# A change to a kernel

A Trainium2 kernel in raw Bass. Each change is traced through the code before it is run; then its result is given, and at the end why.

## The inputs

From the reference program:

~~~python
D_MODEL = 2048
BATCH = 1
SEQ = 256
DEPTH = 1
CHUNK = 64
Q_BLOCK = 128
FOX_HEADS = 8
FOX_HEAD_DIM = 128
DIFF_HEADS = 8
DIFF_QK_DIM = 64
DIFF_HEAD_DIM = 2 * DIFF_QK_DIM
ROPE_DIM = DIFF_QK_DIM // 4
ROPE_THETA = 500000.0
D_FF = 5504
CONV_WIDTH = 3
EPS = 1e-6
NEG_INF = -1e30
FOX_W = FOX_HEADS * FOX_HEAD_DIM
DIFF_W = DIFF_HEADS * DIFF_HEAD_DIM
MIX_W = FOX_W + DIFF_W
IN_COLS = 3 * FOX_W + FOX_HEADS + 3 * DIFF_W
kernel_name = "hybrid_fox_diffattn_convffn"
_drawn_inputs = setup_inputs
def setup_inputs(seed: int = 0) -> dict:
    key = jax.random.key(seed)
    ks = jax.random.split(key, 20)
    f32 = jnp.float32
    nrm = lambda k, shape, s: jax.random.normal(k, shape, f32) * s
    gain = lambda k, shape: 1.0 + 0.02 * jax.random.normal(k, shape, f32)
    return {
        "x": jax.random.normal(ks[0], (BATCH, SEQ, D_MODEL), f32),
        "norm1_g": gain(ks[1], (DEPTH, D_MODEL)),
        "w_in": nrm(ks[2], (DEPTH, D_MODEL, IN_COLS), D_MODEL ** -0.5),
        "b_forget": 3.0 + 0.5 * jax.random.normal(ks[3], (DEPTH, FOX_HEADS), f32),
        "fox_q_g": gain(ks[4], (DEPTH, FOX_HEAD_DIM)),
        "fox_k_g": gain(ks[5], (DEPTH, FOX_HEAD_DIM)),
        "diff_q_g": gain(ks[6], (DEPTH, DIFF_QK_DIM)),
        "diff_k_g": gain(ks[7], (DEPTH, DIFF_QK_DIM)),
        "lam_q1": nrm(ks[8], (DEPTH, DIFF_QK_DIM), 0.1),
        "lam_k1": nrm(ks[9], (DEPTH, DIFF_QK_DIM), 0.1),
        "lam_q2": nrm(ks[10], (DEPTH, DIFF_QK_DIM), 0.1),
        "lam_k2": nrm(ks[11], (DEPTH, DIFF_QK_DIM), 0.1),
        "diff_subln_g": gain(ks[12], (DEPTH, DIFF_HEAD_DIM)),
        "w_out": nrm(ks[13], (DEPTH, MIX_W, D_MODEL), MIX_W ** -0.5),
        "norm2_g": gain(ks[14], (DEPTH, D_MODEL)),
        "w_up": nrm(ks[15], (DEPTH, D_MODEL, 2 * D_FF), D_MODEL ** -0.5),
        "conv_w": nrm(ks[16], (DEPTH, CONV_WIDTH, 2 * D_FF), CONV_WIDTH ** -0.5),
        "conv_b": nrm(ks[17], (DEPTH, 2 * D_FF), 0.02),
        "w_down": nrm(ks[18], (DEPTH, D_FF, D_MODEL), D_FF ** -0.5),
    }
def setup_inputs(seed=0):
    import zlib
    import numpy as np
    out = dict(_drawn_inputs(seed))
    spreads = {}
    factors = {'norm1_g': 2.754,
     'fox_q_g': 8.0,
     'fox_k_g': 8.0,
     'diff_q_g': 4.749,
     'diff_k_g': 5.14,
     'lam_k1': 8.0,
     'lam_q2': 8.0,
     'diff_subln_g': 5.8,
     'norm2_g': 4.179,
     'conv_b': 4.385}
    for name, (base, spread) in spreads.items():
        noise = np.random.default_rng([zlib.crc32(name.encode()), seed]).standard_normal(out[name].shape)
        drawn = base * np.exp(spread * noise) if base else spread * noise
        out[name] = __import__('jax').numpy.asarray(drawn.astype(out[name].dtype))
    for name, factor in factors.items():
        out[name] = (out[name] * factor).astype(out[name].dtype)
    return out
~~~

## The kernel

This version passes the check below. Parts that the changes do not touch are left out, as marked.

~~~python
from contextlib import ExitStack
import numpy as np
import concourse.bass as bass
from concourse import mybir
F32 = mybir.dt.float32
F32R = mybir.dt.float32r
ALU = mybir.AluOpType
ACT = mybir.ActivationFunctionType
AX_X = mybir.AxisListType.X
P = 128
S, D, F = 256, 2048, 5504
H = 8
HD = 128
HEADS = 2 * H
M = S // P
KT = D // P
FT = F // P
QKV = 3 * HD
CHUNK, ROPE_HALF, DQK = 64, 8, 64
EPS = 1e-6
NEG = -1e30
LAMBDA_INIT = 0.2
RING = 4
PW = 1024
W0 = 2 * (QKV + H)
W1 = 2 * QKV
WARM_UP = 11
XW = 2 * S
IN_PIECES = 8 * HEADS
OUT_PIECES, UP_PIECES, DOWN_PIECES = KT * KT // 8, 2 * FT * KT // 8, FT * KT // 8
OUT0 = IN_PIECES
UP0 = OUT0 + OUT_PIECES
DOWN0 = UP0 + UP_PIECES
ALL_PIECES = DOWN0 + DOWN_PIECES
OCTET = 8
SROW = P + S
TW = 8 * 4 * ROPE_HALF
C_TRIG, C_ID, C_DM, C_FM, C_END = np.cumsum([0, 8 * ROPE_HALF, P, SROW, SROW]).tolist()
C_EARLY = C_DM + P
R_DG, R_BF, R_LAM, R_FG, R_END = np.cumsum([0, 8 * 2 * ROPE_HALF // 2, M * H, 4 * DQK, 2 * HD]).tolist()
V_G1, V_G2, V_SG, V_DQ, V_DK, V_CW, V_END = np.cumsum([0, KT, KT, 1, 1, 1, 8 * FT]).tolist()
B_T, B_S, B_O = 4, 5, 7
OUT_BANKS = [0, 1, 6, 3] + [4, 5, 0, 1] * 3
PAIR = [(h, b) for b in range(3) for h in (0, 1)] + [(0, 3)] + [(h, c - h) for c in range(4, 8) for h in (0, 1)] + [(1, 7)]
X_BEFORE = (2, 4, 5, 6, 8, 10, 12)
PAIR_END0 = PAIR.index((0, 7)) + 1
FOX_AT = dict(turn=2, scores=3, probs=5, values=6)
FOX1_AT = dict(turn=2, scores=3, probs=6, values=7)
DIFF_AT = dict(turn=2, scores=3, probs=6, values=7)
TRAIL_AT = dict(sums=1, norm=2, turn=4, hi=5, lo=6)
FORGET_AT = dict(scale=0, logits=0, exp=1, log=2, turn=3)
OUT_AT = dict(turn=1, scores=2, probs=4, values=5)
def hybrid_layer_kernel(nc, xT_d, w0_d, win_d, wrest_d, const_d, row_d, vec_d, out_d):
    c_d = nc.dram_tensor("c_scratch", (H, S), F32, kind="Internal").ap()
    with ExitStack() as ctx:
        def sb(name, cols, dt=F32, parts=P, stack=ctx):
            return stack.enter_context(nc.sbuf_tensor(name, [parts, cols], dt))
        def sem(name):
            return ctx.enter_context(nc.semaphore(name))
        ps = ctx.enter_context(nc.psum_tensor("ps", [P, 8 * 512], F32))
        raw = sb("raw", RING * PW)
        w_hi = sb("w_hi", RING * PW, F32R)
        w_lo = sb("w_lo", RING * PW, F32R)
        xT = sb("xT", KT * S)
        xs = sb("xs", KT * 2 * S, F32R)
        vec = sb("vec", V_END)
        r2bc = sb("r2bc", S)
        sqt = sb("sqt", 2 * S)
        accx = sb("accx", S)
        ones_mean = sb("ones_mean", P)
        lo_t = sb("lo_t", 2 * S)
        s_t = sb("s_t", 2 * S)
        u_t = sb("u_t", 2 * (S + 2))
        y2_t = sb("y2_t", 2 * S)
        y1_t = sb("y1_t", 2 * S)
        silu_t = sb("silu_t", S)
        a_t = sb("a_t", S)
        xu = sb("xu", 2 * S)
        ms2 = y2_t[:, S:2 * S]
        with ExitStack() as att:
            def sa(name, cols, dt=F32, parts=P):
                return sb(name, cols, dt, parts, att)
            mixed = sa("mixed", KT * 2 * S, F32R)
            hbias = sa("hbias", SROW)
            const = sa("const", C_END)
            row = sa("row", R_END)
# ... lines 87 to 112 left out
            s_sb = sa("s_sb", 2 * SROW)
            pd = sa("pd", SROW)
            pT = sa("pT", SROW)
            osq = sa("osq", S)
            on = sa("on", S)
            qkT = sa("qkT", 512)
        a_s = sb("a_s", FT * 2 * S, F32R)
        x_landed = [sem(f"x_landed{c}") for c in range(8)]
        raw_landed = [sem(f"raw_landed{s}") for s in range(RING)]
        vec_landed, conv_landed, const_landed = sem("vec_landed"), sem("conv_landed"), sem("const_landed")
        row_landed = sem("row_landed")
        c_stored, cbc_landed, cq_landed = sem("c_stored"), sem("cbc_landed"), sem("cq_landed")
        ones_set, pad_set = sem("ones_set"), sem("pad_set")
# ... lines 126 to 134 left out
        hi_ready, split_done, piece_used = sem("hi_ready"), sem("split_done"), sem("piece_used")
# ... lines 136 to 148 left out
        head_bias, z_raw = sem("head_bias"), sem("z_raw")
        xu_done, x1_done, x1hi_done, x1sq_done = sem("xu_done"), sem("x1_done"), sem("x1hi_done"), sem("x1sq_done")
        x1sum_done, h2_ready, rms2_mm, r2_ready = sem("x1sum_done"), sem("h2_ready"), sem("rms2_mm"), sem("r2_ready")
        g_lo, g_sum, g_u, g_y2, g_y1, g_y, g_silu = [sem(f"g_{n}") for n in ("lo", "sum", "u", "y2", "y1", "y", "silu")]
        v_lo, v_sum, v_u, v_y2, v_y1, v_y = [sem(f"v_{n}") for n in ("lo", "sum", "u", "y2", "y1", "y")]
        a_done, a_hi, a_lo = sem("a_done"), sem("a_hi"), sem("a_lo")
        lo_summed, tile_summed = sem("lo_summed"), sem("tile_summed")
        ou_done, o_done, stored = sem("ou_done"), sem("o_done"), sem("stored")
        def bank(b, lo=0, n=512):
            return ps[:, b * 512 + lo:b * 512 + lo + n]
        def f32(ap):
            return ap.bitcast(F32)
        def slot(t, s, n=PW, at=0):
            return t[:, s * PW + at:s * PW + at + n]
        def tile(t, i, n=S, width=S, at=0):
            return t[:, bass.ds(i * width + at, n)]
        def weave(ap):
            return ap.rearrange("p (k q) -> p q k", k=2)
        def part(t, h):
            return t.rearrange("p (k h j) -> p h k j", k=2, h=2)[:, h]
        def by_half(ap):
            return ap.rearrange("p (k j) -> p k j", k=2)
        def by_parity(ap):
            return ap.rearrange("p (j k) -> p k j", k=2)
        ident = const[:, C_ID:C_ID + P]
        block = ctx.enter_context(nc.Block())
        @block.sync
        def _(sp):
            def load_x(b):
                sp.dma_start(xT[:, b * XW:(b + 1) * XW], xT_d[:, b * XW:(b + 1) * XW]).then_inc(x_landed[b], 16)
            half = W0 // 2
            sp.dma_start(vec[:, 0:V_CW], vec_d[:, 0:V_CW]).then_inc(vec_landed, 16)
            load_x(0)
            sp.dma_start(raw[:, 0:half], w0_d[0][:, 0:half]).then_inc(w_first, 16)
            sp.dma_start(raw[:, half:W0], w0_d[0][:, half:W0]).then_inc(raw_landed[0], 16)
            for g, (h, b) in enumerate(PAIR):
                if g in X_BEFORE:
                    load_x(X_BEFORE.index(g) + 1)
                if g >= RING:
                    sp.wait_ge(split_done, g - RING + 1)
                if g and h == 0:
                    sp.dma_start(slot(raw, g % RING, W0), w0_d[b]).then_inc(raw_landed[g % RING], 16)
                if h == 1:
                    sp.dma_start(slot(raw, g % RING, W1), win_d[b * P:(b + 1) * P, :]).then_inc(raw_landed[g % RING], 16)
                if g == 9:
                    sp.dma_start(row[:, 0:R_FG], row_d[0:1, 0:R_FG].partition_broadcast(P)).then_inc(row_landed, 16)
            def in_pieces(i):
                for b in range(RING):
                    sp.wait_ge(split_done, i * RING + (b - RING + 1))
                    sp.dma_start(slot(raw, b, W1), win_d[bass.ds(i * (RING * P) + (b - 8) * P, P), :]
                                 ).then_inc(raw_landed[b], 16)
            sp.dma_start(const[:, 0:C_EARLY], const_d[:, 0:C_EARLY]).then_inc(const_landed, 16)
            with sp.Fori(4, 15) as i:
                in_pieces(i)
            sp.wait_ge(c_ready, 1)
            sp.dma_start(c_d, cT[:]).then_inc(c_stored, 16)
            sp.dma_start(row[:, R_FG:R_END], row_d[0:1, R_FG:R_END].partition_broadcast(P)).then_inc(fox_landed, 16)
            sp.dma_start(const[:, C_FM:C_FM + P], const_d[:, C_EARLY:C_EARLY + P]).then_inc(fox_landed, 16)
            in_pieces(15)
            in_pieces(16)
            sp.wait_ge(c_stored, 16)
            sp.dma_start(cbc[:], c_d.rearrange("h s -> (h s)").partition_broadcast(P)).then_inc(cbc_landed, 16)
            sp.dma_start(cq[:], c_d.rearrange("h (m p) -> p (h m)", p=P), allow_slow_non_contiguous=True
                         ).then_inc(cq_landed, 16)
            with sp.Fori(17, IN_PIECES // RING) as i:
                in_pieces(i)
            sp.dma_start(vec[:, V_CW:V_END], vec_d[:, V_CW:V_END]).then_inc(conv_landed, 16)
            with sp.Fori(IN_PIECES // RING, ALL_PIECES // RING) as i:
                for b in range(RING):
                    sp.wait_ge(split_done, i * RING + (b - RING + 1))
                    sp.dma_start(slot(raw, b), wrest_d[bass.ds(i * (RING * P) + (b - IN_PIECES) * P, P), :]
                                 ).then_inc(raw_landed[b], 16)
            for g in range(ALL_PIECES // RING * RING, ALL_PIECES):
                sp.wait_ge(split_done, g - RING + 1)
                sp.dma_start(slot(raw, g % RING), wrest_d[(g - IN_PIECES) * P:(g - IN_PIECES + 1) * P, :]
                             ).then_inc(raw_landed[g % RING], 16)
            for n in range(KT):
                sp.wait_ge(o_done, n + 1)
                sp.dma_start(out_d[n * P:(n + 1) * P, :], tile(xT, n)).then_inc(stored, 16)
            sp.wait_ge(stored, 16 * KT)
        @block.tensor
        def _(pe):
            def mm3_tokens(p, W, kt, s, k2):
                wh, wl = weave(slot(w_hi, s, W, k2 * W)), weave(slot(w_lo, s, W, k2 * W))
                for m in range(M):
                    o = bank(2 * p + m, 0, W)
                    xh = xs[:, kt * 2 * S + m * P:kt * 2 * S + (m + 1) * P]
                    xl = xs[:, kt * 2 * S + S + m * P:kt * 2 * S + S + (m + 1) * P]
                    pe.matmul(o, xh, wh, start=(kt == 0), stop=False, skip_group_check=True)
                    pe.matmul(o, xh, wl, start=False, stop=False, skip_group_check=True)
                    last = pe.matmul(o, xl, wh, start=False, stop=(kt == KT - 1), skip_group_check=True)
                return last
            def mm3_features(b, s, t, acts, start, stop):
                pe.matmul(bank(b), slot(w_hi, s, P, t * P), weave(acts), start=start, stop=False, skip_group_check=True)
                return pe.matmul(bank(b, S, S), slot(w_lo, s, P, t * P), part(acts, 0).rearrange("p k j -> p j k"),
                                 start=False, stop=stop, skip_group_check=True)
            def transposes(f, p, kind):
                pe.wait_ge(normed if kind == "fox" else rope_done, f)
                for i in range(2 * M):
                    qk, m = i // M, i % M
                    c = (p * M + m) * 2 * HD + qk * HD
                    last = pe.transpose(bank(B_T, i * P, P), qn[:, c:c + HD], ident)
                last.then_inc(tp_done, 1)
# ... lines 252 to 260 left out
            def prob_transposes(f, kind):
                pe.wait_ge(p_ready, f)
                src = s_sb if kind == "fox" else pd
                for i in range(3):
                    last = pe.transpose(bank(B_T, i * P, P), src[:, i * P:(i + 1) * P], ident)
                last.then_inc(pt_done, 1)
# ... lines 267 to 280 left out
            def out_transposes(f):
                pe.wait_ge(onorm_done, f)
                for m in range(M):
                    last = pe.transpose(bank(B_O, S + m * P, P), on[:, m * P:(m + 1) * P], ident)
                last.then_inc(oturn_done, 1)
            def forget_turn():
                pe.wait_ge(nlf_ready, 1)
                for m in range(M):
                    last = pe.transpose(ps[0:H, B_T * 512 + m * P:B_T * 512 + (m + 1) * P],
                                        z[:, 5 * M * H + m * H:5 * M * H + (m + 1) * H], ident)
                last.then_inc(c_turned, 1)
            def attention_steps(f, p, kind, b, at):
                if b == at["turn"]:
                    transposes(f, p, kind)
                if b == at["scores"]:
                    scores(f, kind)
                if b == at.get("probs"):
                    prob_transposes(f, kind)
                if b == at.get("values"):
                    values(f, p, kind)
            def projection(f, par, b):
                pe.wait_ge(split_done, f * 8 + (b + 1))
                if b == 0:
                    pe.wait_ge(evac_done, f * 4 - 4)
                for k2 in range(2):
                    last = mm3_tokens(par, QKV, 2 * b + k2, b % RING, k2)
                last.then_inc(piece_used, 1)
# ... lines 308 to 392 left out
            for n in range(4, KT):
                if n >= 6:
                    pe.wait_ge(x1_done, n - 5 if n < 8 else n - 3)
                for b in range(2):
                    g = 8 + 2 * (n - 4) + b
                    pe.wait_ge(split_done, OUT0 + g + 1)
                    for t in range(8):
                        kt = 8 * b + t
                        mxt = mixed[:, kt * 2 * S:(kt + 1) * 2 * S]
                        last = mm3_features(OUT_BANKS[n], g % RING, t, mxt, kt == 0, kt == KT - 1)
                    last.then_inc(piece_used, 1)
            def up_pair(i, first):
                for b in range(4):
                    pe.wait_ge(split_done, i * 4 + (UP0 + b + 1))
                    if b % 2 == 0 and not first:
                        pe.wait_ge(v_sum if b else g_sum, i)
                    for t in range(8):
                        kt = 8 * (b % 2) + t
                        if first and b < 2:
                            pe.wait_ge(h2_ready, kt + 1)
                        hs = xs[:, kt * 2 * S:(kt + 1) * 2 * S]
                        last = mm3_features(6 + b // 2, b, t, hs, kt == 0, kt == KT - 1)
                    last.then_inc(piece_used, 1)
                    if first and b == 1:
                        pe.wait_ge(x1sum_done, KT)
                        pe.matmul(bank(0, 0, S), ones_mean[:], accx[:, 0:S], start=True, stop=True,
                                  skip_group_check=True).then_inc(rms2_mm, 1)
            up_pair(0, True)
            with pe.Fori(1, FT) as i:
                up_pair(i, False)
            def down_piece(d, kt, s, edge=None):
                pe.wait_ge(split_done, d + (DOWN0 + 1))
                if edge == "start0":
                    pe.wait_ge(a_lo, FT - 2)
                    pe.wait_ge(r2_ready, 1)
                for n in range(OCTET):
                    if edge == "start0" and n == 6:
                        pe.wait_ge(g_sum, FT)
                        pe.wait_ge(v_sum, FT)
                    if edge == "start1":
                        pe.wait_ge(o_done, n + 1)
                    last = mm3_features(n, s, n, tile(a_s, kt, 2 * S, 2 * S),
                                        edge in ("start0", "start1"), False)
                    if edge == "lo" and n < OCTET - 1:
                        last.then_inc(lo_summed, 1)
                last.then_inc(piece_used, 1)
            def last_two(d, s, o):
                pe.wait_ge(split_done, DOWN0 + d + 2)
                for n in range(OCTET):
                    pe.wait_ge(ou_done, OCTET * o + n + 1)
                    for k in range(2):
                        kt = FT - 2 + k
                        a = a_s[:, kt * 2 * S:(kt + 1) * 2 * S]
                        ah, al = [part(a, h).rearrange("p k j -> p j k") for h in range(2)]
                        wh, wl = slot(w_hi, s + k, P, n * P), slot(w_lo, s + k, P, n * P)
                        pe.matmul(bank(n, 0, S), wh, ah, start=False, stop=False, skip_group_check=True)
                        pe.matmul(bank(n, 0, S), wh, al, start=False, stop=False, skip_group_check=True)
                        last = pe.matmul(bank(n, 0, S), wl, ah, start=False, stop=(k == 1), skip_group_check=True)
                    if n < OCTET - 1:
                        last.then_inc(tile_summed, 1)
                last.then_inc(piece_used, 2)
            for d in range(4):
                down_piece(d, d, d, "start0" if d == 0 else None)
            with pe.Fori(1, 10) as j:
                for b in range(4):
                    down_piece(j * 4 + b, j * 4 + b, b)
            down_piece(40, 40, 0, "lo")
            pe.wait_ge(a_lo, FT)
            last_two(41, 1, 0)
            down_piece(43, 0, 3, "start1")
            with pe.Fori(11, 20) as j:
                for b in range(4):
                    down_piece(j * 4 + b, j * 4 + (b - FT), b)
            for d in range(80, 84):
                down_piece(d, d - FT, d % RING, "lo" if d == 83 else None)
            last_two(84, 0, 1)
        @block.scalar
        def _(act):
            def split_hi(G, s, round_, w=PW, free=True):
                act.wait_ge(raw_landed[s], round_ * 16)
                if free:
                    act.wait_ge(piece_used, G - (RING - 1))
                act.activation(slot(w_hi, s, w), slot(raw, s, w), ACT.Copy).then_inc(hi_ready, 1)
            def x_hi(kt):
                if kt % 2 == 0:
                    act.wait_ge(x_landed[kt // 2], 16)
                act.activation(xs[:, kt * 2 * S:kt * 2 * S + S], xT[:, kt * S:(kt + 1) * S], ACT.Copy,
                               scale=vec[:, V_G1 + kt:V_G1 + kt + 1]).then_inc(xhi_ready, 1)
            def x_squares(b):
                for k in range(2):
                    if b:
                        act.wait_ge(xacc_done, 2 * b + k - 1)
                    act.activation(sqt[:, k * S:(k + 1) * S], xT[:, (2 * b + k) * S:(2 * b + k + 1) * S],
                                   ACT.Square).then_inc(xsq_done, 1)
            def evacuate(used, par, slot_, scale=True):
                act.wait_ge(piece_used, used)
                scales = [r1[:, m:m + 1] if scale else 1.0 for m in range(M)]
                for m in range(M):
# ... lines 491 to 495 left out
            def guess_rsqrt(y, x, x_ready, ln_done, guess, count):
                act.wait_ge(x_ready, count)
                act.activation(y, x, ACT.Ln).then_inc(ln_done, 1)
                act.wait_ge(ln_done, count)
                act.activation(y, y, ACT.Exp, scale=-0.5).then_inc(guess, 1)
            def copy_qkT(f, kind):
                act.wait_ge(tp_done, f)
                if kind == "fox":
                    act.activation(qkT[:], bank(B_T), ACT.Copy).then_inc(qkT_ready, 1)
                    return
                act.activation(qkT[:, 0:S], bank(B_T, 0, S), ACT.Copy, scale=qsc[:])
                act.activation(qkT[:, S:2 * S], bank(B_T, S, S), ACT.Copy).then_inc(qkT_ready, 1)
# ... lines 508 to 532 left out
            def out_sums(f):
                act.wait_ge(pv_done, f)
                for m in range(M):
                    last = act.activation(osq[:, m * P:(m + 1) * P], bank(B_O, m * P, P), ACT.Square,
                                          accum_out=oss[:, m:m + 1])
                last.then_inc(osq_done, 1)
            def out_guess(f):
                guess_rsqrt(org[:], oms[:], ors_in, ors_ln, ors_guess, f)
# ... lines 541 to 549 left out
            def trailing_steps(f, b):
                if b == TRAIL_AT["sums"]:
                    out_sums(f - 1)
                if b == TRAIL_AT["norm"]:
                    out_guess(f - 1)
                if b == TRAIL_AT["hi"]:
                    mix_hi(f - 1, "diff")
# ... lines 557 to 567 left out
            def head_norm(f, kind):
                n = 4 if kind == "fox" else 8
                guess_rsqrt(rsg[:, 0:n], ss2[:, 0:n], rstd_in, rstd_ln, rstd_guess, f)
            def split_next(f, b, w=W1):
                split_hi(f * 8 + (b + 4), b % RING, f * 2 + (2 + b // 4), w)
# ... lines 573 to 586 left out
            def first_pair(g):
                h, b = PAIR[g]
                if h == 0:
                    for kt in (2 * b, 2 * b + 1):
                        x_hi(kt)
                split_hi(g, g % RING, 1 + g // RING, W1 if h else W0, free=g >= RING)
# ... lines 593 to 668 left out
            def x1_parts(n, par, first=False):
                if not first:
                    act.wait_ge(x1sum_done, n - 1)
                act.wait_ge(x1_done, n + 1)
                act.activation(part(tile(xs, n, 2 * S, 2 * S), 0), by_parity(tile(xT, n)), ACT.Copy,
                               scale=tile(vec, n, 1, 1, V_G2)).then_inc(x1hi_done, 1)
                act.activation(sqt[:, par * S:(par + 1) * S], tile(xT, n), ACT.Square).then_inc(x1sq_done, 1)
# ... lines 676 to 678 left out
            def out_split(g):
                split_hi(OUT0 + g, g % RING, OUT0 // RING + 1 + g // RING)
# ... lines 681 to 694 left out
            def conv_tap2(i, gate):
                u, y2, off = (0, 0, 0) if gate else (S + 2, S, 4)
                act.wait_ge(g_u if gate else v_u, i + 1)
                act.activation(y2_t[:, y2:y2 + S], u_t[:, u + 2:u + 2 + S], ACT.Identity,
                               scale=tile(vec, i, 1, 8, V_CW + off + 2), bias=tile(vec, i, 1, 8, V_CW + off + 3)
                               ).then_inc(g_y2 if gate else v_y2, 1)
            def copy_lo(i, b, gate, first):
                if not first:
                    act.wait_ge(g_sum if gate else v_sum, i)
                lo = 0 if gate else S
                act.activation(lo_t[:, lo:lo + S], bank(6 + (not gate), S, S), ACT.Copy).then_inc(g_lo if gate else v_lo, 1)
            def act_hi(i):
                act.wait_ge(a_done, i + 1)
                act.activation(part(tile(a_s, i, 2 * S, 2 * S), 0), by_half(a_t[:]), ACT.Copy).then_inc(a_hi, 1)
# ... lines 709 to 733 left out
            for s in range(4):
                split_hi(DOWN0 + s + 4, s, DOWN0 // RING + 2)
                if s == 0:
                    conv_tap2(FT - 1, False)
                if s == 1:
                    act_hi(FT - 1)
            with act.Fori(1, 20) as j:
                for b in range(4):
                    split_hi(j * 4 + (DOWN0 + b + 4), b, j + (DOWN0 // RING + 2))
            for s in (80, 81):
                split_hi(DOWN0 + s + 4, s % RING, (DOWN0 + s + 4) // RING + 1)
        @block.vector
        def _(dve):
            def split_lo(G, s, w=PW):
                dve.wait_ge(hi_ready, G + 1)
                dve.tensor_tensor(slot(w_lo, s, w), slot(raw, s, w), f32(slot(w_hi, s, w)),
                                  ALU.subtract).then_inc(split_done, 1)
            def x_lo(kt):
                dve.wait_ge(xhi_ready, kt + 1)
                c = kt * 2 * S
                dve.scalar_tensor_tensor(out=xs[:, c + S:c + 2 * S], in0=xT[:, kt * S:(kt + 1) * S],
                                         scalar=vec[:, V_G1 + kt:V_G1 + kt + 1], in1=f32(xs[:, c:c + S]),
                                         op0=ALU.mult, op1=ALU.subtract).then_inc(xs_ready, 1)
            def newton(out, x, y, t, guess, count, sq_done, half_done, done):
                dve.wait_ge(guess, count)
                dve.tensor_tensor(t, y, y, ALU.mult).then_inc(sq_done, 1)
                dve.wait_ge(sq_done, count)
                dve.scalar_tensor_tensor(out=t, in0=x, scalar=-0.5, in1=t, op0=ALU.mult, op1=ALU.mult).then_inc(half_done, 1)
                dve.wait_ge(half_done, count)
                dve.scalar_tensor_tensor(out=out, in0=t, scalar=1.5, in1=y, op0=ALU.add, op1=ALU.mult).then_inc(done, 1)
            def head_squares(f, kind):
                n = 4 if kind == "fox" else 8
                dve.wait_ge(evac_done, f * 4 - 2)
                dve.tensor_reduce(ss[:, 0:n], sq[:].rearrange("p (n w) -> p n w", w=2 * M * HD // n), AX_X,
                                  ALU.add).then_inc(sumsq_done, 1)
# ... lines 769 to 847 left out
            def out_stats(f):
                dve.wait_ge(osq_done, f)
                dve.scalar_tensor_tensor(out=oms[:], in0=oss[:], scalar=1.0 / HD, in1=tile(le, f % 2, M, M), op0=ALU.mult,
                                         op1=ALU.add).then_inc(ors_in, 1)
            def norm_o(f):
                newton(ors[:], oms[:], org[:], onm[:], ors_guess, f, ors_sq, ors_half, ors_done)
                dve.wait_ge(ors_done, f)
                for m in range(M):
                    last = dve.tensor_scalar(on[:, m * P:(m + 1) * P], bank(B_O, m * P, P), ors[:, m:m + 1], None, ALU.mult)
                last.then_inc(onorm_done, 1)
# ... lines 858 to 878 left out
            def z_part(i):
                return z[:, i * M * H:(i + 1) * M * H]
            def before_split(f, kind, b, at, trail=False):
                if b == at["scores"]:
                    row_maxima(f, kind)
                if b == at["scores"] + 1:
                    normalise(f, kind)
                if trail and b == TRAIL_AT["lo"]:
                    mix_lo(f - 1, "diff")
# ... lines 888 to 908 left out
            def mean_square_x():
                dve.wait_ge(xmean_mm, 1)
                dve.tensor_scalar(rms_in[:], bank(B_S + 1, 0, M), EPS, None, ALU.add).then_inc(r1_in, 1)
                dve.wait_ge(r1_in, 1)
                dve.tensor_scalar(eps_q[:], rms_in[:], DQK * EPS, None, ALU.mult).then_inc(eps_ready, 1)
            def rms_x():
                newton(r1[:], rms_in[:], r1g[:], nt1[:], r1_guess, 1, r1_sq, r1_half, r1_ready)
            def lam():
                dve.wait_ge(lam_exp, 1)
                dve.tensor_tensor(lams[:, 0:1], lams[:, 3:4], lams[:, 2:3], ALU.subtract).then_inc(par_step, 1)
                dve.wait_ge(par_step, 1)
                dve.tensor_scalar(lams[:, 1:2], lams[:, 0:1], -LAMBDA_INIT, None, ALU.add).then_inc(lam_ready, 1)
# ... lines 921 to 928 left out
            def forget_log():
                dve.wait_ge(z_ln, 1)
                dve.tensor_tensor(z_part(5), z_part(4), z_part(0), ALU.subtract).then_inc(nlf_ready, 1)
            def forget_sums():
                dve.wait_ge(c_turned, 1)
                dve.tensor_tensor_scan(cT[:], ones_row[:], ps[0:H, B_T * 512:B_T * 512 + S], 0.0, ALU.mult,
                                       ALU.add).then_inc(c_ready, 1)
            def split_next(f, b, w=W1):
                split_lo(f * 8 + (b + 4), b % RING, w)
            def forget_steps(b):
                if b == FORGET_AT["logits"]:
                    forget_logits()
                if b == FORGET_AT["turn"]:
                    forget_sums()
# ... lines 943 to 1038 left out
            def x1_tile(n, b, par):
                u = by_half(xu[:, par * S:(par + 1) * S])
                dve.tensor_tensor(u, by_parity(bank(b, S, S)), by_half(tile(xT, n)), ALU.add).then_inc(xu_done, 1)
                dve.wait_ge(xu_done, n + 1)
                dve.tensor_tensor(by_half(tile(xT, n)), by_parity(bank(b, 0, S)), u, ALU.add).then_inc(x1_done, 1)
            def x1_lo(n):
                dve.wait_ge(x1hi_done, n + 1)
                xst = tile(xs, n, 2 * S, 2 * S)
                dve.scalar_tensor_tensor(out=part(xst, 1), in0=by_parity(tile(xT, n)), scalar=tile(vec, n, 1, 1, V_G2),
                                         in1=part(f32(xst), 0), op0=ALU.mult,
                                         op1=ALU.subtract).then_inc(h2_ready, 1)
# ... lines 1050 to 1054 left out
            def out_split(g):
                split_lo(OUT0 + g, g % RING)
            def out_tile(n):
                if n >= 4:
                    dve.wait_ge(piece_used, OUT0 + 2 * n + 2)
                x1_tile(n, OUT_BANKS[n], n % 2)
# ... lines 1061 to 1097 left out
            def gate_times_value(i):
                dve.wait_ge(v_y, i + 1)
                dve.wait_ge(g_silu, i + 1)
                dve.tensor_tensor(a_t[:], silu_t[:], y1_t[:, S:2 * S], ALU.mult).then_inc(a_done, 1)
            def act_lo(i):
                dve.wait_ge(a_hi, i + 1)
                ast = tile(a_s, i, 2 * S, 2 * S)
                dve.tensor_tensor(part(ast, 1), by_half(a_t[:]), part(f32(ast), 0), ALU.subtract).then_inc(a_lo, 1)
            def up_frame(i, first):
                for b in range(4):
# ... lines 1108 to 1113 left out
                    if b == 1:
                        if first:
                            dve.wait_ge(rms2_mm, 1)
                            dve.tensor_scalar(ms2[:], bank(0, 0, S), EPS, None, ALU.add).then_inc(r2_in, 1)
                            newton(r2bc[:], ms2[:], sqt[:, 0:S], sqt[:, S:2 * S], r2_guess, 1, r2_sq, r2_half, r2_ready)
                        sum_halves(i, True, first)
# ... lines 1120 to 1128 left out
                split_lo(DOWN0 + s + 4, s)
                if s == 0:
                    conv_taps(FT - 1, False)
                    gate_times_value(FT - 1)
                if s == 1:
                    act_lo(FT - 1)
            def add_lows(o):
                for n in range(OCTET):
                    t = OCTET * o + n
                    if n < OCTET - 1:
                        dve.wait_ge(lo_summed, (OCTET - 1) * o + n + 1)
                    else:
                        dve.wait_ge(piece_used, DOWN0 + FT * (o + 1) - 2)
                    x = by_half(xT[:, t * S:(t + 1) * S])
                    dve.tensor_tensor(x, by_parity(bank(n, S, S)), x, ALU.add).then_inc(ou_done, 1)
            def add_highs(o):
                for n in range(OCTET):
                    t = OCTET * o + n
                    if n < OCTET - 1:
                        dve.wait_ge(tile_summed, (OCTET - 1) * o + n + 1)
                    else:
                        dve.wait_ge(piece_used, DOWN0 + FT * (o + 1))
                    x = by_half(xT[:, t * S:(t + 1) * S])
                    dve.tensor_tensor(x, by_parity(bank(n, 0, S)), x, ALU.add).then_inc(o_done, 1)
            with dve.Fori(1, 9) as j:
                for b in range(4):
                    split_lo(j * 4 + (DOWN0 + b + 4), b)
            for s in (40, 41, 42):
                split_lo(DOWN0 + s, s % RING)
            add_lows(0)
            for s in (43, 44):
                split_lo(DOWN0 + s, s % RING)
            add_highs(0)
            for s in (45, 46, 47):
                split_lo(DOWN0 + s, s % RING)
            with dve.Fori(11, 20) as j:
                for b in range(4):
                    split_lo(j * 4 + (DOWN0 + b + 4), b)
            for s in (80, 81):
                split_lo(DOWN0 + s + 4, s % RING)
            add_lows(1)
            add_highs(1)
        @block.gpsimd
        def _(pool):
            def gain_tables():
                for m in range(M):
                    at = m * TW // M
                    table = trig[:, at:at + TW // M].rearrange("p (n a d) -> p n a d", n=4, a=2)
                    angles = const[:, C_TRIG + m * 4 * ROPE_HALF:C_TRIG + (m + 1) * 4 * ROPE_HALF]
                    angles = angles.rearrange("p (a d) -> p a d", a=2).unsqueeze(1).to_broadcast([P, 4, 2, 2 * ROPE_HALF])
                    gains = row[:, R_DG:R_BF].rearrange("p (n d) -> p n d", n=4)
                    last = pool.tensor_tensor(table, angles, gains.unsqueeze(2).to_broadcast([P, 4, 2, 2 * ROPE_HALF]),
                                              ALU.mult)
                last.then_inc(trig_ready, 1)
            def rotate(f, p):
# ... lines 1184 to 1190 left out
                pool.tensor_tensor(q4.rearrange("p n (a d) -> p n a d", a=2), prod[:, :, :, 0:ROPE_HALF],
                                   prod[:, :, :, ROPE_HALF:2 * ROPE_HALF], ALU.add).then_inc(rope_done, 1)
            pool.memset(const[:, C_DM + P:C_DM + 2 * P], 0.0)
            pool.memset(const[:, C_FM + P:C_FM + 2 * P], 0.0)
# ... lines 1195 to 1227 left out
            def scale_up(i, gate, first):
                off, u = (0, 2) if gate else (S, S + 4)
                pool.wait_ge(g_sum if gate else v_sum, i + 1)
                if not first:
                    pool.wait_ge(g_y if gate else v_y, i)
                pool.tensor_tensor(u_t[:, u:u + S], s_t[:, off:off + S], r2bc[:], ALU.mult).then_inc(g_u if gate else v_u, 1)
# ... lines 1234 to 1238 left out
def lay_out(x, norm1_g, w_in, b_forget, fox_q_g, fox_k_g, diff_q_g, diff_k_g, lam_q1, lam_k1, lam_q2, lam_k2,
            diff_subln_g, w_out, norm2_g, w_up, conv_w, conv_b, w_down):
    f = np.ascontiguousarray
    rows = lambda a: a[0].reshape(KT, P, -1)
    w = np.asarray(w_in)[0]
    fw = H * HD
    cut = [w[:, i * fw:(i + 1) * fw] for i in range(3)] + [w[:, 3 * fw + H + i * fw:3 * fw + H + (i + 1) * fw] for i in range(3)]
    flog = w[:, 3 * fw:3 * fw + H]
    def head(j):
        q, k, v = cut[3:6] if j < H else cut[0:3]
        c = slice((j % H) * HD, (j % H + 1) * HD)
        cols = [q[:, c], k[:, c], v[:, c]] + ([flog] if j == 0 else [])
        a = np.concatenate(cols, axis=1)
        a = np.concatenate([a[:, 0::2], a[:, 1::2]], axis=1)
        return a.reshape(8, 2, P, -1).transpose(0, 2, 1, 3).reshape(8, P, -1)
    win = np.concatenate([head(j) for j in range(1, HEADS)]).reshape(-1, W1)
    wo = np.asarray(w_out)[0].reshape(KT, P, KT, P)
    wo = np.concatenate([wo[H:], wo[:H]])
    out0 = wo[:, :, 0:4].reshape(8, 2, P, 4, P).transpose(0, 2, 1, 3, 4).reshape(8 * P, PW)
    out1 = wo[:, :, 4:].reshape(2, 8, P, KT - 4, P).transpose(3, 0, 2, 1, 4).reshape(-1, PW)
    wu = np.asarray(w_up)[0].reshape(2, 8, P, 2, FT, P)
    up = wu.transpose(4, 3, 0, 2, 1, 5).reshape(-1, PW)
    wd = np.asarray(w_down)[0].reshape(FT, P, 2, PW)
    down = wd.transpose(2, 0, 1, 3).reshape(-1, PW)
    i = np.arange(P)
    causal = np.where(i[None, :] <= i[:, None], 0.0, NEG).astype(np.float32)
    chunk = np.where(i[None, :] // CHUNK <= i[:, None] // CHUNK, 0.0, NEG).astype(np.float32)
    inv = (np.float32(500000.0) ** (-np.arange(0, 16, 2, dtype=np.float32) / np.float32(16))).astype(np.float32)
    ang = np.arange(S, dtype=np.float32)[:, None] * inv[None, :]
    cos, sin = np.cos(ang).astype(np.float32), np.sin(ang).astype(np.float32)
    trig = np.concatenate([cos, -sin, sin, cos], axis=1).reshape(M, P, -1).transpose(1, 0, 2).reshape(P, -1)
    const = np.concatenate([trig, np.eye(P, dtype=np.float32), chunk, causal], axis=1)
    dq, dk = diff_q_g[0], diff_k_g[0]
    turn = 2 * ROPE_HALF
    row = np.concatenate([dq[:turn], dq[:turn], dk[:turn], dk[:turn], b_forget[0], b_forget[0],
                          lam_q1[0], lam_k1[0], lam_q2[0], lam_k2[0], fox_q_g[0], fox_k_g[0]])[None]
    def turned(g, fill):
        return np.tile(np.concatenate([np.full(2 * ROPE_HALF, fill, np.float32), g[2 * ROPE_HALF:]]), 2)[:, None]
    cw = np.concatenate([np.asarray(conv_w)[0], np.asarray(conv_b)], axis=0)
    cw = cw.reshape(4, 2, FT, P).transpose(3, 2, 1, 0).reshape(P, -1)
    vec = np.concatenate([norm1_g[0].reshape(KT, P).T, norm2_g[0].reshape(KT, P).T, diff_subln_g[0][:, None],
                          turned(dq, 1.0), turned(dk, DQK ** -0.5), cw], axis=1)
    xT = np.asarray(x)[0].T.reshape(KT, P, S).transpose(1, 0, 2).reshape(P, -1)
    return dict(xT=f(xT), w0=f(head(0)), win=f(win), wrest=f(np.concatenate([out0, out1, up, down])), const=f(const),
                row=f(row), vec=f(vec))
def kernel(**inputs):
    import concourse.bacc as bacc
    from concourse.bass_utils import run_bass_kernel_spmd
    arrays = lay_out(**{k: np.asarray(v) for k, v in inputs.items()})
    nc = bacc.Bacc("TRN2", target_bir_lowering=False, num_devices=1)
    args = [nc.dram_tensor("in_" + n, a.shape, F32, kind="ExternalInput").ap() for n, a in arrays.items()]
    out = nc.dram_tensor("out", (D, S), F32, kind="ExternalOutput").ap()
    hybrid_layer_kernel(nc, *args, out)
    got = run_bass_kernel_spmd(nc, [{"in_" + n: a for n, a in arrays.items()}], core_ids=[0]).results[0]["out"]
    return np.ascontiguousarray(got.T).reshape(1, S, D)
~~~

## The check

Each version is built for the chip and then run in the instruction-level simulator with its race detector on. The run must end, and the outputs must be finite and agree with the reference within bounds. A version can fail by a data race, a semaphore race, a deadlock, NaN or inf, wrong values, a read of memory that it has not written, or a refusal by the build. The simulator fills memory that was never written with NaN and refuses most reads of bytes that still belong to an earlier tile.

## Change 1, to the kernel above

~~~diff
--- before.py
+++ after.py
@@ -32,7 +32,9 @@
 UP0 = OUT0 + OUT_PIECES
 DOWN0 = UP0 + UP_PIECES
 ALL_PIECES = DOWN0 + DOWN_PIECES
-OCTET = 8
+BLOCK = 512
+HALF = BLOCK // 2
+BLOCKS = [(m, blk) for blk in range(2) for m in range(M)]
 SROW = P + S
 TW = 8 * 4 * ROPE_HALF
 C_TRIG, C_ID, C_DM, C_FM, C_END = np.cumsum([0, 8 * ROPE_HALF, P, SROW, SROW]).tolist()
@@ -62,7 +64,6 @@
         w_hi = sb("w_hi", RING * PW, F32R)
         w_lo = sb("w_lo", RING * PW, F32R)
         xT = sb("xT", KT * S)
-        xs = sb("xs", KT * 2 * S, F32R)
         vec = sb("vec", V_END)
         r2bc = sb("r2bc", S)
         sqt = sb("sqt", 2 * S)
@@ -77,6 +78,8 @@
         a_t = sb("a_t", S)
         xu = sb("xu", 2 * S)
         ms2 = y2_t[:, S:2 * S]
+        up_in, hidden = ExitStack(), ExitStack()
+        xs = sb("xs", KT * 2 * S, F32R, stack=up_in)
         with ExitStack() as att:
             def sa(name, cols, dt=F32, parts=P):
                 return sb(name, cols, dt, parts, att)
@@ -116,7 +119,10 @@
             osq = sa("osq", S)
             on = sa("on", S)
             qkT = sa("qkT", 512)
-        a_s = sb("a_s", FT * 2 * S, F32R)
+        a_s = sb("a_s", FT * 2 * S, F32R, stack=hidden)
+        hidden.close()
+        up_in.close()
+        x1_t, x1_tok = sb("x1_t", KT * S), sb("x1_tok", M * D)
         x_landed = [sem(f"x_landed{c}") for c in range(8)]
         raw_landed = [sem(f"raw_landed{s}") for s in range(RING)]
         vec_landed, conv_landed, const_landed = sem("vec_landed"), sem("conv_landed"), sem("const_landed")
@@ -152,8 +158,8 @@
         g_lo, g_sum, g_u, g_y2, g_y1, g_y, g_silu = [sem(f"g_{n}") for n in ("lo", "sum", "u", "y2", "y1", "y", "silu")]
         v_lo, v_sum, v_u, v_y2, v_y1, v_y = [sem(f"v_{n}") for n in ("lo", "sum", "u", "y2", "y1", "y")]
         a_done, a_hi, a_lo = sem("a_done"), sem("a_hi"), sem("a_lo")
-        lo_summed, tile_summed = sem("lo_summed"), sem("tile_summed")
-        ou_done, o_done, stored = sem("ou_done"), sem("o_done"), sem("stored")
+        x1_turned, x1_moved, tile_summed = sem("x1_turned"), sem("x1_moved"), sem("tile_summed")
+        o_done, stored = sem("o_done"), sem("stored")
         def bank(b, lo=0, n=512):
             return ps[:, b * 512 + lo:b * 512 + lo + n]
         def f32(ap):
@@ -170,6 +176,10 @@
             return ap.rearrange("p (k j) -> p k j", k=2)
         def by_parity(ap):
             return ap.rearrange("p (j k) -> p k j", k=2)
+        def down_bank(o, m, blk):
+            return 4 * o + 2 * m + blk
+        def x1_block(o, m, blk, at=0, n=BLOCK):
+            return x1_tok[:, m * D + o * PW + blk * BLOCK + at:m * D + o * PW + blk * BLOCK + at + n]
         ident = const[:, C_ID:C_ID + P]
         block = ctx.enter_context(nc.Block())
         @block.sync
@@ -222,10 +232,17 @@
                 sp.wait_ge(split_done, g - RING + 1)
                 sp.dma_start(slot(raw, g % RING), wrest_d[(g - IN_PIECES) * P:(g - IN_PIECES + 1) * P, :]
                              ).then_inc(raw_landed[g % RING], 16)
-            for n in range(KT):
-                sp.wait_ge(o_done, n + 1)
-                sp.dma_start(out_d[n * P:(n + 1) * P, :], tile(xT, n)).then_inc(stored, 16)
-            sp.wait_ge(stored, 16 * KT)
+            def store(count, o, m, blk, at=0, n=BLOCK):
+                sp.wait_ge(o_done, count)
+                c = o * PW + blk * BLOCK + at
+                sp.dma_start(out_d[m * P:(m + 1) * P, c:c + n], x1_block(o, m, blk, at, n)).then_inc(stored, 16)
+            for n, (m, blk) in enumerate(BLOCKS):
+                store(n + 1, 0, m, blk)
+            for n, (m, blk) in enumerate(BLOCKS[:-1]):
+                store(n + 5, 1, m, blk)
+            store(8, 1, *BLOCKS[-1], 0, HALF)
+            store(9, 1, *BLOCKS[-1], HALF, HALF)
+            sp.wait_ge(stored, 16 * 9)
         @block.tensor
         def _(pe):
             def mm3_tokens(p, W, kt, s, k2):
@@ -420,52 +437,45 @@
             up_pair(0, True)
             with pe.Fori(1, FT) as i:
                 up_pair(i, False)
-            def down_piece(d, kt, s, edge=None):
+            def mm3_down(to, m, blk, kt, s, start, stop, at=0):
+                ah, al = [tile(a_s, kt, P, 2 * S, m * S + h * P) for h in range(2)]
+                q, n = at // 2, to.shape[1] // 2
+                wh, wl = [weave(slot(w, s, BLOCK, blk * BLOCK))[:, q:q + n] for w in (w_hi, w_lo)]
+                pe.matmul(to, ah, wh, start=start, stop=False, skip_group_check=True)
+                pe.matmul(to, ah, wl, start=False, stop=False, skip_group_check=True)
+                return pe.matmul(to, al, wh, start=False, stop=stop, skip_group_check=True)
+            def down_piece(d, o, kt, s, start=False):
                 pe.wait_ge(split_done, d + (DOWN0 + 1))
-                if edge == "start0":
-                    pe.wait_ge(a_lo, FT - 2)
-                    pe.wait_ge(r2_ready, 1)
-                for n in range(OCTET):
-                    if edge == "start0" and n == 6:
-                        pe.wait_ge(g_sum, FT)
-                        pe.wait_ge(v_sum, FT)
-                    if edge == "start1":
-                        pe.wait_ge(o_done, n + 1)
-                    last = mm3_features(n, s, n, tile(a_s, kt, 2 * S, 2 * S),
-                                        edge in ("start0", "start1"), False)
-                    if edge == "lo" and n < OCTET - 1:
-                        last.then_inc(lo_summed, 1)
+                for m, blk in BLOCKS:
+                    last = mm3_down(bank(down_bank(o, m, blk)), m, blk, kt, s, start, False)
                 last.then_inc(piece_used, 1)
-            def last_two(d, s, o):
+            def last_two(d, o):
                 pe.wait_ge(split_done, DOWN0 + d + 2)
-                for n in range(OCTET):
-                    pe.wait_ge(ou_done, OCTET * o + n + 1)
+                for n, (m, blk) in enumerate(BLOCKS[:3 + (o == 0)]):
                     for k in range(2):
-                        kt = FT - 2 + k
-                        a = a_s[:, kt * 2 * S:(kt + 1) * 2 * S]
-                        ah, al = [part(a, h).rearrange("p k j -> p j k") for h in range(2)]
-                        wh, wl = slot(w_hi, s + k, P, n * P), slot(w_lo, s + k, P, n * P)
-                        pe.matmul(bank(n, 0, S), wh, ah, start=False, stop=False, skip_group_check=True)
-                        pe.matmul(bank(n, 0, S), wh, al, start=False, stop=False, skip_group_check=True)
-                        last = pe.matmul(bank(n, 0, S), wl, ah, start=False, stop=(k == 1), skip_group_check=True)
-                    if n < OCTET - 1:
+                        last = mm3_down(bank(down_bank(o, m, blk)), m, blk, FT - 2 + k, (d + k) % RING, False, k == 1)
+                    if n < 3:
                         last.then_inc(tile_summed, 1)
+                if o:
+                    m, blk = BLOCKS[3]
+                    pe.wait_ge(o_done, 1)
+                    for k in range(2):
+                        last = mm3_down(bank(down_bank(o, m, blk), 0, HALF), m, blk, FT - 2 + k, (d + k) % RING, False, k == 1)
+                    last.then_inc(tile_summed, 1)
+                    for k in range(2):
+                        last = mm3_down(bank(0, 0, HALF), m, blk, FT - 2 + k, (d + k) % RING, k == 0, k == 1, HALF)
                 last.then_inc(piece_used, 2)
-            for d in range(4):
-                down_piece(d, d, d, "start0" if d == 0 else None)
-            with pe.Fori(1, 10) as j:
-                for b in range(4):
-                    down_piece(j * 4 + b, j * 4 + b, b)
-            down_piece(40, 40, 0, "lo")
+            pe.wait_ge(r2_ready, 1)
+            pe.wait_ge(a_lo, FT - 2)
+            for d in range(FT - 2):
+                down_piece(d, 0, d, d % RING, d == 0)
             pe.wait_ge(a_lo, FT)
-            last_two(41, 1, 0)
-            down_piece(43, 0, 3, "start1")
-            with pe.Fori(11, 20) as j:
-                for b in range(4):
-                    down_piece(j * 4 + b, j * 4 + (b - FT), b)
-            for d in range(80, 84):
-                down_piece(d, d - FT, d % RING, "lo" if d == 83 else None)
-            last_two(84, 0, 1)
+            last_two(FT - 2, 0)
+            pe.wait_ge(g_sum, FT)
+            pe.wait_ge(v_sum, FT)
+            for d in range(FT, 2 * FT - 2):
+                down_piece(d, 1, d - FT, d % RING, d == FT)
+            last_two(2 * FT - 2, 1)
         @block.scalar
         def _(act):
             def split_hi(G, s, round_, w=PW, free=True):
@@ -737,7 +747,18 @@
                     conv_tap2(FT - 1, False)
                 if s == 1:
                     act_hi(FT - 1)
-            with act.Fori(1, 20) as j:
+            def move_block(i, jj):
+                src = x1_t[32 * i:32 * (i + 1), :].rearrange("p (n m t) -> p m n t", n=KT, m=M)[:, :, :, 32 * jj:32 * (jj + 1)]
+                dst = x1_tok[32 * jj:32 * (jj + 1), :].rearrange("p (m n d) -> p m n d", n=KT, m=M)[:, :, :, 32 * i:32 * (i + 1)]
+                act.activation(dst, src, ACT.Copy).then_inc(x1_moved, 1)
+            with act.Fori(1, 4) as j:
+                for b in range(4):
+                    split_hi(j * 4 + (DOWN0 + b + 4), b, j + (DOWN0 // RING + 2))
+            act.wait_ge(x1_turned, KT)
+            for s in range(16, 32):
+                split_hi(DOWN0 + s + 4, s % RING, s // RING + (DOWN0 // RING + 2))
+                move_block(s // 4 - 4, s % 4)
+            with act.Fori(8, 20) as j:
                 for b in range(4):
                     split_hi(j * 4 + (DOWN0 + b + 4), b, j + (DOWN0 // RING + 2))
             for s in (80, 81):
@@ -1132,33 +1153,30 @@
                     gate_times_value(FT - 1)
                 if s == 1:
                     act_lo(FT - 1)
-            def add_lows(o):
-                for n in range(OCTET):
-                    t = OCTET * o + n
-                    if n < OCTET - 1:
-                        dve.wait_ge(lo_summed, (OCTET - 1) * o + n + 1)
+            def add_x1(o):
+                for n, (m, blk) in enumerate(BLOCKS):
+                    if n < 3 + o:
+                        dve.wait_ge(tile_summed, 3 * o + n + 1)
                     else:
-                        dve.wait_ge(piece_used, DOWN0 + FT * (o + 1) - 2)
-                    x = by_half(xT[:, t * S:(t + 1) * S])
-                    dve.tensor_tensor(x, by_parity(bank(n, S, S)), x, ALU.add).then_inc(ou_done, 1)
-            def add_highs(o):
-                for n in range(OCTET):
-                    t = OCTET * o + n
-                    if n < OCTET - 1:
-                        dve.wait_ge(tile_summed, (OCTET - 1) * o + n + 1)
-                    else:
-                        dve.wait_ge(piece_used, DOWN0 + FT * (o + 1))
-                    x = by_half(xT[:, t * S:(t + 1) * S])
-                    dve.tensor_tensor(x, by_parity(bank(n, 0, S)), x, ALU.add).then_inc(o_done, 1)
-            with dve.Fori(1, 9) as j:
+                        dve.wait_ge(piece_used, DOWN0 + FT)
+                    x1 = x1_block(o, m, blk)
+                    dve.tensor_tensor(x1, bank(down_bank(o, m, blk)), x1, ALU.add).then_inc(o_done, 1)
+                if o:
+                    dve.wait_ge(piece_used, ALL_PIECES)
+                    dve.wait_ge(o_done, 8)
+                    x1 = x1_block(o, *BLOCKS[3], HALF, HALF)
+                    dve.tensor_tensor(x1, bank(0, 0, HALF), x1, ALU.add).then_inc(o_done, 1)
+            dve.wait_ge(piece_used, DOWN0)
+            for s in range(4, 12):
+                split_lo(DOWN0 + s + 4, s % RING)
+                for n in (2 * (s - 4), 2 * (s - 4) + 1):
+                    dve.transpose(x1_t[:, n * S:(n + 1) * S], tile(xT, n)).then_inc(x1_turned, 1)
+            with dve.Fori(3, 10) as j:
                 for b in range(4):
                     split_lo(j * 4 + (DOWN0 + b + 4), b)
-            for s in (40, 41, 42):
-                split_lo(DOWN0 + s, s % RING)
-            add_lows(0)
-            for s in (43, 44):
-                split_lo(DOWN0 + s, s % RING)
-            add_highs(0)
+            split_lo(DOWN0 + 44, 0)
+            dve.wait_ge(x1_moved, 16)
+            add_x1(0)
             for s in (45, 46, 47):
                 split_lo(DOWN0 + s, s % RING)
             with dve.Fori(11, 20) as j:
@@ -1166,8 +1184,7 @@
                     split_lo(j * 4 + (DOWN0 + b + 4), b)
             for s in (80, 81):
                 split_lo(DOWN0 + s + 4, s % RING)
-            add_lows(1)
-            add_highs(1)
+            add_x1(1)
         @block.gpsimd
         def _(pool):
             def gain_tables():
@@ -1258,8 +1275,8 @@
     out1 = wo[:, :, 4:].reshape(2, 8, P, KT - 4, P).transpose(3, 0, 2, 1, 4).reshape(-1, PW)
     wu = np.asarray(w_up)[0].reshape(2, 8, P, 2, FT, P)
     up = wu.transpose(4, 3, 0, 2, 1, 5).reshape(-1, PW)
-    wd = np.asarray(w_down)[0].reshape(FT, P, 2, PW)
-    down = wd.transpose(2, 0, 1, 3).reshape(-1, PW)
+    wd = np.asarray(w_down)[0].reshape(FT, P, 2, 2, BLOCK // 2, 2)
+    down = wd.transpose(2, 0, 1, 3, 5, 4).reshape(-1, PW)
     i = np.arange(P)
     causal = np.where(i[None, :] <= i[:, None], 0.0, NEG).astype(np.float32)
     chunk = np.where(i[None, :] // CHUNK <= i[:, None] // CHUNK, 0.0, NEG).astype(np.float32)
@@ -1287,7 +1304,7 @@
     arrays = lay_out(**{k: np.asarray(v) for k, v in inputs.items()})
     nc = bacc.Bacc("TRN2", target_bir_lowering=False, num_devices=1)
     args = [nc.dram_tensor("in_" + n, a.shape, F32, kind="ExternalInput").ap() for n, a in arrays.items()]
-    out = nc.dram_tensor("out", (D, S), F32, kind="ExternalOutput").ap()
+    out = nc.dram_tensor("out", (S, D), F32, kind="ExternalOutput").ap()
     hybrid_layer_kernel(nc, *args, out)
     got = run_bass_kernel_spmd(nc, [{"in_" + n: a for n, a in arrays.items()}], core_ids=[0]).results[0]["out"]
-    return np.ascontiguousarray(got.T).reshape(1, S, D)
+    return got.reshape(1, S, D)
~~~

### Trace

1. The diff in order, no judgement.
 - Constants: `OCTET` goes; `BLOCK`=512, `HALF`=256, `BLOCKS`=[(0,0),(1,0),(0,1),(1,1)].
 - SBUF: `xs` moves to stack `up_in`, `a_s` to `hidden`; both close, then `x1_t` and `x1_tok` are allocated.
 - Semaphores: `lo_summed`, `ou_done` go; `x1_turned`, `x1_moved` come. Helpers `down_bank`, `x1_block` come.
 - SP: nine token-major stores.
 - PE: down projection with activations stationary, banks 0-3 then 4-7.
 - ACT: sixteen `move_block` copies between splits.
 - DVE: sixteen transposes, `add_x1`.
 - Host: `wd` reordered; `out` becomes (S, D).

2. Space. `xs` is 8192 fp32 columns, 32 KiB per partition; `x1_t` and `x1_tok` are 4096 columns each, 16+16 KiB. They are allocated after `hidden.close()` and `up_in.close()`, in last-in-first-out order, so they cover the bytes of `xs`. `a_s` still starts above `xs`, where `att` stood, so the peak is base + `xs` + max(att, `a_s`), as before. Growth is nil.

3. Do the transposes overwrite `xs` while PE reads it? DVE has `dve.wait_ge(piece_used, DOWN0)` first. IN is 128, OUT 32, UP 172, so `DOWN0`=332, and the count reaches 332 with the last up piece. PE matmuls complete in program order by the Trainium skill's TensorE page, so every `xs` read is over. DVE's own `xs` writes passed through `h2_ready`, and ACT's through `x1hi_done`. ACT's writes to `x1_tok` follow `x1_turned` ≥ 16, which lies after that wait. These bytes are ordered.

4. Does the transpose plus move give token-major x1? The Trainium skill's VectorE page says the DVE transposes 32×32 blocks independently. Then `x1_t[32i+a, 256n+32J+b]` is feature 128n+32i+b, token 32J+a. `move_block(i, jj)` reads J=4m+jj as [a, m, n, b] and writes `x1_tok[32jj+a, m*2048+128n+32i+b]`. That is token 128m+32jj+a at feature 128n+32i+b, correct. First call s=16: i=0, jj=0; middle s=22: i=1, jj=2; last s=31: i=3, jj=3. All sixteen quadrant pairs occur, so every byte of `x1_tok` is written. Each side has one partition dim at step one row and three free dims; starts are multiples of 32. The block shape is a multiple of 32 both ways and both operands are fp32 in SBUF. xT holds x1 now, since `x1_tile` wrote it and `x1_done` was consumed.

5. Weights. `wd` goes to (o, FT, P, blk, parity, 256). A slot column is blk*512+parity*256+q, and `weave` returns [P, 256, 2] where (q, k) is column 2q+k: natural order. For `at`=256, q=128 and n=128, giving columns 256..511. The shape matches a 2-D output of 256, as in `mm3_tokens`. Piece d=43*o+kt matches the row order.

6. Activations. `act_hi` writes token 128k+j to column k*256+h*128+j. The new `ah` reads `kt*512 + m*256 + h*128`, P wide: hi then lo of token block m. Output partition j is token 128m+j. Products hi·hi, hi·lo, lo·hi are kept.

7. PSUM for o=0. Banks are 2m+blk, in order 0, 2, 1, 3. The last reader of bank 0 is `ms2`, closed by `r2_ready`; banks 1 and 3 were read by DVE's x1 tiles, before that on the same chain. Bank 2 was in attention, finished before the out projection's consumers. Up uses 6 and 7 only. `a_lo` ≥ 41 covers kt 0..40 and `a_lo` ≥ 43 the last two.

8. PSUM for o=1. Banks 4..7. Banks 6 and 7 are freed by `g_sum` and `v_sum` ≥ 43; 4 and 5 were last read as x1 tiles 12 and 13. DVE may be adding banks 0-3 meanwhile: disjoint. The last block puts kt 41, 42 of columns 0..255 into bank 7, and of columns 256..511 into bank 0 with `start` at k=0. Is bank 0 still being read? `pe.wait_ge(o_done, 1)` is met by the completed add of bank 0. Bank 7's upper half keeps kt 0..40; DVE adds bank 7 whole after `tile_summed` 7, when PE writes only bank 0, then adds bank 0 to the upper half. The sum is complete and no bank is shared at once.

9. Semaphore counts. `tile_summed`: 3 from o=0, then 3+1, total 7; DVE waits 1, 2, 3 and 4, 5, 6, 7. Block 3 of o=0 waits `piece_used` 332+43; 41 single increments plus 2 give 43. The end waits `ALL_PIECES`=418=332+86. `o_done`: 4, then 4, then 1; SP waits 1..4, 5..7, 8, 9. The second add on the last block waits `o_done` 8, so its read-after-write is closed. The store after 8 reads columns 0..255 of the block while DVE may write 256..511: disjoint. `stored` is 4+3+2=9 increments of 16, waited for as a total.

10. Split sequence. ACT down indices: 4..7, 8..19, 20..35, 36..83, 84, 85. The round at s=16 is 4+85, continuing j. DVE: 4..7, 8..15, 16..43, 44, 45..47, 48..83, 84, 85. Both are gap-free with slot index%4.

11. Deadlock? DVE stops at `x1_moved` 16 with splits to 44 done. ACT needs `x1_turned` 16, given with split 15, and for split 35 `piece_used` 332+32, which PE reaches. Split 44 needs 332+41: pieces 0..40 are used singly, met. `last_two(41, 0)` needs `split_done` 332+43, met. Split 45 needs 332+42, reached by the increment of 2. At the end, split 85 needs 332+82; PE then reaches `last_two(84, 1)` with `split_done` 418. No cycle.

12. Removed waits: the per-tile `o_done` guarded reuse of eight shared banks, and the o halves now differ in bank, with bank 0's reuse under its own wait; `ou_done` kept PE's last two `kt` behind DVE's `add_lows` read of the same bank, and `add_lows` is gone. `add_x1` reads ACT's bytes after `x1_moved` 16. It has one PSUM and one SBUF input, which is legal.

13. Host: rows m*128+p, columns o*1024+blk*512+at agree with `x1_block`; the reshape to (1, S, D) needs no transpose.

14. Left-out bodies (`sum_halves`, `up_frame`, `conv_taps`) are not guessed at; the printed names they feed are unchanged. No fault was found. The riskiest access is the reuse of `xs` by `x1_t`, closed by `dve.wait_ge(piece_used, DOWN0)`; next is bank 0's late reuse, closed by `pe.wait_ge(o_done, 1)`. A residual risk lies in the builder's treatment of the fp32 DVE transpose, on which the Trainium skill does not say more than the block form. The forecast is a pass.

Verdict before the run: it passes the check (chance of passing: 85 in 100).

### Result

The version passed the check. It also gave the right result on a Trainium2 chip.

## Why change 1 passed

A near version failed with a data race:

~~~text
PsumBankConflict: PSUM bank conflict (core 0): DVE READ(ps) and the earlier PE WRITE(ps) both use PSUM bank 3, partitions 0-31, and nothing orders them: the earlier instruction is PE instruction #5554 and engine DVE is only synchronized with PE instructions through #5548.
Prior Instruction I-3180 :  PE Matmult out=[dt.float32@ps_set+1792:[[4096, 128], [1, 256]]] in=[dt.float32r@w_hi_set+2688:[[4096, 128], [1, 128], [256, 2]], dt.float32r@a_s_set+21888:[[22016, 128], [1, 128]]] start_tensor_calc=False stop_tensor_calc=True tile_size=(128, 128) tile_position=(0, 0)  update:S[piece_used]+=2
[cut]
~~~

From that version to this one (the hunks that bear on the fault; 3 others are left out):

~~~diff
--- before.py
+++ after.py
@@ -34,5 +34,6 @@
 ALL_PIECES = DOWN0 + DOWN_PIECES
 BLOCK = 512
-LAST = [(0, 0, 2), (1, 0, 2), (0, 1, 2), (1, 1, 0), (1, 1, 1)]
+HALF = BLOCK // 2
+BLOCKS = [(m, blk) for blk in range(2) for m in range(M)]
 SROW = P + S
 TW = 8 * 4 * ROPE_HALF
@@ -176,7 +177,8 @@
         def by_parity(ap):
             return ap.rearrange("p (j k) -> p k j", k=2)
-        def out_block(o, m, blk, half=2):
-            n, at = (BLOCK, 0) if half == 2 else (BLOCK // 2, half * BLOCK // 2)
-            return bank(4 * o + 2 * m + blk, at, n), x1_tok[:, m * D + o * PW + blk * BLOCK + at:m * D + o * PW + blk * BLOCK + at + n]
+        def down_bank(o, m, blk):
+            return 4 * o + 2 * m + blk
+        def x1_block(o, m, blk, at=0, n=BLOCK):
+            return x1_tok[:, m * D + o * PW + blk * BLOCK + at:m * D + o * PW + blk * BLOCK + at + n]
         ident = const[:, C_ID:C_ID + P]
         block = ctx.enter_context(nc.Block())
@@ -443,15 +447,22 @@
             def down_piece(d, o, kt, s, start=False):
                 pe.wait_ge(split_done, d + (DOWN0 + 1))
-                for blk in range(2):
-                    for m in range(M):
-                        last = mm3_down(o, m, blk, kt, s, start, False)
+                for m, blk in BLOCKS:
+                    last = mm3_down(bank(down_bank(o, m, blk)), m, blk, kt, s, start, False)
                 last.then_inc(piece_used, 1)
-            def last_two(d, s, o):
+            def last_two(d, o):
                 pe.wait_ge(split_done, DOWN0 + d + 2)
-                for n, (m, blk, half) in enumerate(LAST):
+                for n, (m, blk) in enumerate(BLOCKS[:3 + (o == 0)]):
                     for k in range(2):
-                        last = mm3_down(o, m, blk, FT - 2 + k, (s + k) % RING, False, k == 1, half)
-                    if n < len(LAST) - 1:
+                        last = mm3_down(bank(down_bank(o, m, blk)), m, blk, FT - 2 + k, (d + k) % RING, False, k == 1)
+                    if n < 3:
                         last.then_inc(tile_summed, 1)
+                if o:
+                    m, blk = BLOCKS[3]
+                    pe.wait_ge(o_done, 1)
+                    for k in range(2):
+                        last = mm3_down(bank(down_bank(o, m, blk), 0, HALF), m, blk, FT - 2 + k, (d + k) % RING, False, k == 1)
+                    last.then_inc(tile_summed, 1)
+                    for k in range(2):
+                        last = mm3_down(bank(0, 0, HALF), m, blk, FT - 2 + k, (d + k) % RING, k == 0, k == 1, HALF)
                 last.then_inc(piece_used, 2)
             pe.wait_ge(r2_ready, 1)
@@ -1144,11 +1155,16 @@
                     act_lo(FT - 1)
             def add_x1(o):
-                for n, (m, blk, half) in enumerate(LAST):
-                    if n < len(LAST) - 1:
-                        dve.wait_ge(tile_summed, (len(LAST) - 1) * o + n + 1)
+                for n, (m, blk) in enumerate(BLOCKS):
+                    if n < 3 + o:
+                        dve.wait_ge(tile_summed, 3 * o + n + 1)
                     else:
-                        dve.wait_ge(piece_used, DOWN0 + FT * (o + 1))
-                    sums, x1 = out_block(o, m, blk, half)
-                    dve.tensor_tensor(x1, sums, x1, ALU.add).then_inc(o_done, 1)
+                        dve.wait_ge(piece_used, DOWN0 + FT)
+                    x1 = x1_block(o, m, blk)
+                    dve.tensor_tensor(x1, bank(down_bank(o, m, blk)), x1, ALU.add).then_inc(o_done, 1)
+                if o:
+                    dve.wait_ge(piece_used, ALL_PIECES)
+                    dve.wait_ge(o_done, 8)
+                    x1 = x1_block(o, *BLOCKS[3], HALF, HALF)
+                    dve.tensor_tensor(x1, bank(0, 0, HALF), x1, ALU.add).then_inc(o_done, 1)
             dve.wait_ge(piece_used, DOWN0)
             for s in range(4, 12):
~~~

The easiest place to break is the tail of the down projection, where DVE should start on the last block before PE has finished it. The Trainium skill's PSUM page gives the rule: two engines must not touch one bank and quadrant at once, even at disjoint columns.

The near version split the block with `LAST = [..., (1, 1, 0), (1, 1, 1)]`, both halves in one bank, and raised `tile_summed` after the first. In the message the PE write is at `ps_set+1792`: bank 3, column 256, the second half. DVE was synchronized only through #5548; #5554 is six matmuls later, exactly two `kt` times three products. The add of the second half waits for the `piece_used` count that #5554 itself raises, so the read is the add of the first half.

For o=0 this version sums bank 3 whole, and DVE waits `dve.wait_ge(piece_used, DOWN0 + FT)`. For o=1 the last two `kt` of the late half go to another bank, while its `kt` 0..40 stay in bank 7: `mm3_down(bank(0, 0, HALF), ...)` with `start` at `k == 0`, after `pe.wait_ge(o_done, 1)` has freed bank 0. DVE then reads bank 7 while PE writes only bank 0, and adds bank 0 after `dve.wait_ge(piece_used, ALL_PIECES)`. The near version's fault on a chip is not run; the PSUM page reports wrong reads and a collision error there.

The trace in hindsight. The forecast was right. Step 8 decided it: bank 7 is read while "PE writes only bank 0", and `o_done` 1 frees bank 0; step 9 counts the waits correctly.

Step 7 is false where it says "Up uses 6 and 7 only": `up_pair(0, True)` also writes `bank(0, 0, S)` for the mean square. The same step's `r2_ready` wait covers that bank, so nothing changes. Its sentence on bank 2 in attention rests on left-out lines.

The other counts hold when recomputed: 332, 418, seven `tile_summed`, nine `o_done`, splits 4 to 85. The result settles step 14's doubt on the fp32 DVE transpose, in the check and on the chip.

To carry over. When a final PSUM block is split so that the reader can start early, check that the part still being written lies in another bank than the part being read, and that a wait on the earlier reader frees that other bank before it is reused.
